# A change to a kernel

A Trainium2 kernel in raw Bass. Each change is traced through the code before it is run; then its result is given, and at the end why.

## The inputs

From the reference program:

~~~python
D_MODEL = 1024
BATCH = 1
SEQ = 512
DEPTH = 2
N_META = 16
BLOCK = 128
A_HEADS = 8
A_HEAD_DIM = 64
IDX_HEADS = 8
IDX_DIM = 64
TOPK_MAX = 256
N_BUCKETS = 32
MAX_DISTANCE = 128
B_HEADS = 4
B_QK_DIM = 128
B_V_DIM = 256
ROPE_BASE = 10000.0
C_HEADS = 16
C_HEAD_DIM = 64
D_FF = 2816
CONV_WIDTH = 3
EPS = 1e-6
A_Q = A_HEADS * A_HEAD_DIM
A_IQ = IDX_HEADS * IDX_DIM
B_QK = B_HEADS * B_QK_DIM
B_V = B_HEADS * B_V_DIM
EVEN_SPLITS = [A_Q, A_Q, A_Q, A_IQ, IDX_DIM, IDX_HEADS, B_QK, B_QK, B_V, B_V]
EVEN_IN = sum(EVEN_SPLITS)
EVEN_OUT = A_Q + B_V
C_W = C_HEADS * C_HEAD_DIM
ODD_IN = 3 * C_W
DEPTH_2 = 1
HEAD_DIM = 64
FOX_HEADS = 4
FOX_W = FOX_HEADS * HEAD_DIM
CONV_W = 256
CONV_K = 3
MLSTM_HEADS = 4
MLSTM_W = MLSTM_HEADS * HEAD_DIM
MLSTM_CHUNK = 64
SWA_Q_HEADS = 8
SWA_KV_HEADS = 2
SWA_W = SWA_Q_HEADS * HEAD_DIM
SWA_KV_W = SWA_KV_HEADS * HEAD_DIM
WINDOW = 128
Q_BLOCK = 128
REL_BUCKETS = 32
REL_MAX_DIST = 128
N_BRANCH = 4
IN_COLS = sum(SPLIT_SIZES)
def setup_inputs(seed=0):
    out = dict(first_inputs(seed))
    for name, value in second_inputs(seed + 1).items():
        if name != "x":
            out[name + "_2"] = value
    return out
def setup_inputs(seed=0):
    import zlib
    import numpy as np
    out = dict(_drawn_inputs(seed))
    spreads = {}
    factors = {'ffn_conv_b': 5.952,
     'fox_q_gain_2': 6.751,
     'fox_k_gain_2': 8.0,
     'mlstm_i_bias_2': 200.0,
     'mlstm_h_gain_2': 3.963,
     'swa_q_gain_2': 8.0,
     'swa_k_gain_2': 8.0,
     'swa_sinks_2': 171.665,
     'rel_bias_2': 2.968}
    for name, (base, spread) in spreads.items():
        noise = np.random.default_rng([zlib.crc32(name.encode()), seed]).standard_normal(out[name].shape)
        drawn = base * np.exp(spread * noise) if base else spread * noise
        out[name] = __import__('jax').numpy.asarray(drawn.astype(out[name].dtype))
    for name, factor in factors.items():
        out[name] = (out[name] * factor).astype(out[name].dtype)
    return out
~~~

## The kernel

This version passes the check below. Parts that the changes do not touch are left out, as marked.

~~~python
from contextlib import ExitStack, contextmanager
import numpy as np
import concourse.bass as bass
from concourse import mybir
F32 = mybir.dt.float32
F32R = mybir.dt.float32r
ALU = mybir.AluOpType
ACT = mybir.ActivationFunctionType
AX_X = mybir.AxisListType.X
P = 128
D = 1024
KB = D // P
META = 16
SEQ = 512
T1 = META + SEQ
LEAD = 4
# ... lines 17 to 44 left out
        self.sem, self.made, self.read = sem, Count(), {}
    def by(self, ins, k=1):
        ins.then_inc(self.sem, k)
        self.made.step(k)
# ... lines 49 to 52 left out
    def last(self, eng):
        eng.wait_ge(self.sem, self.made.value())
class Stage:
    def __init__(self, name, first, units, trips=1):
        self.name, self.first, self.units, self.trips = name, first, units, trips
        self.advance = units // 4 if trips > 1 else 0
        assert trips == 1 or units % 4 == 0
        self.end = first + units * trips
def make_plan():
    plan, at = {}, 0
    def add(name, units, trips=1):
# ... lines 64 to 68 left out
    add("b_v0", 4), add("b_q0", 2), add("b_k0", 2), add("b_g0", 4)
    add("b_q1", 2), add("b_k1", 2), add("b_v1", 4)
    add("a_out", 8), add("b_g1", 4)
    add("b_out", 4, 2)
    for l in range(3):
# ... lines 74 to 83 left out
        for c, (_, n) in enumerate(CHUNKS):
# ... lines 85 to 88 left out
PLAN = make_plan()
UNITS = PLAN["total"]
PARAMS = {}
def lay_params():
    at = 0
    for name, cols in (("g_mix0", 8), ("g_ffn0", 8), ("g_mix1", 8), ("g_ffn1", 8), ("g_final", 8), ("g_attn", 8),
                       ("g_ffn2", 8), ("gn", 8), ("conv0", 4 * FB), ("conv1", 4 * FB), ("conv2", 6), ("fq", 1),
                       ("fk", 1), ("sq", 1), ("sk", 1), ("mh", 2), ("rowbias", 1),
                       ("g_both", 8)):
        PARAMS[name] = (at, cols)
        at += cols
    return at
NPARAM = lay_params()
CONSTS = {"ident": (0, 128), "ones": (128, 128), "causal": (256, 512), "causalT": (768, 128)}
NCONST = 896
# ... lines 104 to 110 stand in the diff
        at += cols
    return at
NEXTRA = lay_extra()
# ... lines 114 to 117 left out
def program(nc, xT, w_all, params, consts, extra, sinks, relb1, relb2, scratch, out):
    ctx = ExitStack()
    with ctx:
        def sb(name, shape, dt=F32):
            return ctx.enter_context(nc.sbuf_tensor(name, shape, dt))
        def sem(name):
            return ctx.enter_context(nc.semaphore(name))
        def signal(name):
            return Signal(sem(name))
        ps = ctx.enter_context(nc.psum_tensor("ps", [P, 8, 512], F32))
# ... lines 128 to 135 left out
        def moving(x, b, c0, c1):
            if len(x.shape) == 3:
                return x[:, b, c0:c1]
            h = c0 // (T1 // 2)
            return x[:, b, h, c0 - h * (T1 // 2):c1 - h * (T1 // 2)]
# ... lines 141 to 154 left out
        arena = sb("arena", [P, ARENA])
# ... lines 156 to 162 left out
        class Cut:
            def __init__(self, at=0, arena=arena):
                self.at, self.arena = at, arena
                self.end = 2 * YW if arena is Yf else ARENA
            def __call__(self, words, rows=P, **dims):
                v = self.arena[0:rows, self.at:self.at + words]
                self.at += words
                assert self.at <= self.end, self.at
# ... lines 171 to 176 left out
        split_ready = [sem(f"split_ready{j}") for j in range(4)]
        unit_done = [sem(f"unit_done{j}") for j in range(4)]
        acc_free = [sem(f"acc_free{j}") for j in range(4)]
# ... lines 180 to 185 left out
        y_ready = signal("y_ready")
        sq_made, sq_used, rms_sum, rms_std = (signal(n) for n in ("sq_made", "sq_used", "rms_sum", "rms_std"))
        n_hi = signal("n_hi")
# ... lines 189 to 198 stand in the diff
            "m_std", "mg_sum", "mg_hi", "memset_done", "stage_dve", "o_used", "row_done", "gain_both", "rs_first",
            "rs_mean", "rs_second", "gate_act", "row_bias", "out_gate", "u_made", "u_read", "mo_exp", "m_sq",
            "e_read", "m_h", "m_hi", "m_y", "m_lo", "ret_t", "ret_sum", "ret_sq", "ret_hi", "ret_y", "ret_lo",
# ... lines 202 to 208 left out
        def loop(eng, trips, counts):
            with eng.Fori(0, trips) as i:
# ... lines 211 to 215 left out
        def halves(T):
            return [(0, T // 2), (T // 2, T)] if T != T2 else [(0, T2)]
        def spans(T, b):
            return [(LEAD, T3)] if T == T3 and b >= 2 else halves(T)
# ... lines 220 to 224 left out
        def cols(ap, T):
            return ap.rearrange("p (h n) -> p h n", h=2) if T != T2 else ap
        def wait_evacuated(eng, stage):
            for j in range(4):
                eng.wait_ge(acc_free[j], (stage.end - j + 3) // 4)
# ... lines 230 to 236 left out
        def pe_first(pe, units, T, before=None, both=False):
# ... lines 238 to 243 left out
            for group in groups:
# ... lines 245 to 247 left out
                for stage, b in group[1]:
                    j, n = unit(stage, b)
                    if k == 0:
                        pe.wait_ge(split_ready[j], n)
# ... lines 252 to 270 left out
        def three_products(pe, bank, j, k, x, blk, first, last, T=T1):
# ... lines 272 to 276 left out
        def woven_group(pe, u, k, bank, before, x=None, last=KB - 1, T=T1):
            j, n = u % 4, u // 4 + 1
            if k == 0:
                pe.wait_ge(split_ready[j], n)
# ... lines 281 to 284 left out
        def woven_evac(v, u, bank, dst, scale=1.0):
# ... lines 286 to 296 left out
        def pe_units(pe, stage, T, src=None, blocks=tuple(range(KB)), groups=None, only=None, start=0, ready=None):
            sh, sl = src if src else normed(T)
            def body(i):
                for b in (range(stage.units) if only is None else only):
                    j, n = unit(stage, b, i)
                    pe.wait_ge(split_ready[j], n)
# ... lines 303 to 322 left out
        def evac_units(v, stage, T, dst, scale=1.0, only=None):
# ... lines 324 to 334 left out
        def evac_trip(v, stage, i, dst, n):
            for b in range(n):
                j, k = unit(stage, b, i)
                v.wait_ge(unit_done[j], k)
                v.tensor_tensor(dst[:, b], acc(j, T2), rs_view(T2), ALU.mult).then_inc(acc_free[j], 1)
# ... lines 340 to 350 left out
        def evac_act(act, stage, T, dst, func, only=None):
# ... lines 352 to 368 left out
        def norm_views(T, both=False):
            cut = Cut()
            sq, total = cut(4 * T, a=4), cut(T)
# ... lines 372 to 386 left out
        def norm_act(act, stage, T, off, gain, first, then=None, both=False):
# ... lines 388 to 417 left out
        def norm_dve(v, stage, T, off, gain, first, both=False):
# ... lines 419 to 449 left out
        def first_views():
            cut = Cut()
# ... lines 452 to 477 left out
        def first_dve(v, gain):
            squares, total = first_views()
            xh, xl = normed(T1)
            def low(j):
                v.wait_ge(hi_split, j + 1)
                v.tensor_tensor(wl[:, j], raw[:, j], wh[:, j].bitcast(F32), ALU.subtract).then_inc(split_ready[j], 1)
# ... lines 484 to 502 left out
        def ffn_views(T, TU):
            cut = Cut()
            return cut(2 * (T + 2), a=2), cut(2 * TU, a=2), cut(2 * TU, a=2), cut(2 * TU, a=2)
        def ffn_act(act, l):
            T, TU = FFN_T[l]
            gs, c1, sg, t = ffn_views(T, TU)
# ... lines 509 to 534 left out
        def ffn_dve(v, l, off):
            T, TU = FFN_T[l]
            skip = T - TU
            gs, c1, sg, t = ffn_views(T, TU)
# ... lines 539 to 589 left out
        def ffn_pe(pe, l):
            T, TU = FFN_T[l]
# ... lines 592 to 597 left out
        def turn_pe(pe, jobs, between=None, base=6, first=0):
# ... lines 599 to 608 left out
        def flip_over(pe, dst, src, at=0):
# ... lines 610 to 628 left out
        def turn_copy(eng, who, jobs, scale=1.0, between=None, base=6, first=0, centred=None):
            c = turn_count.setdefault(who, [0, 0])
            for n, (_, copies) in enumerate(jobs, first):
                q = n % 2
                c[q] += 1
                if between:
                    between(n)
                if centred is not None and who == "act":
                    eng.wait_ge(turn_done[q].sem, c[q])
                    turn_out[q].by(centred_copy(eng, centred, jobs[n - first], q, base))
                if centred is not None or (who == "act") != (q == 0):
                    continue
                eng.wait_ge(turn_done[q].sem, c[q])
                for a, (rows, bank_cols, dst) in enumerate(copies):
                    src = ps[0:rows, base + q, bank_cols[0]:bank_cols[1]]
                    if len(dst.shape) == 3:
                        src = src.rearrange("p (a b) -> p a b", a=dst.shape[1])
                    if who == "act":
                        ins = eng.activation(dst, src, ACT.Copy, scale=scale)
                    else:
                        ins = eng.tensor_scalar(dst, src, scale, None, ALU.mult)
                    if a == len(copies) - 1:
                        turn_out[q].by(ins)
        def v_jobs(vT, V, T, nb):
            jobs = []
            for s in range(-(-T // P)):
                R = min(P, T - P * s)
                for b0 in range(0, nb, 4):
                    n = min(4, nb - b0)
                    jobs.append(([(vT[:, b0 + b, P * s:P * s + R], P * b) for b in range(n)],
                                 [(R, (0, P * n), V[0:R, s, P * b0:P * (b0 + n)])]))
            return jobs
# ... lines 661 to 698 left out
        def pairs_views(cut, tail, width=T1):
# ... lines 700 to 707 left out
        def pairs_pe(pe, cases, p, done=0, fill=None):
            N = len(cases)
            for n in range(N + 3):
                if fill:
                    fill(n, 0)
                if 0 <= n - 3 < N:
# ... lines 714 to 717 left out
                    if m >= banks:
                        pe.wait_ge(sig["p_lo"].sem, done + m + 1 - banks)
# ... lines 720 to 778 left out
                    sig["p_lo"].by(v.tensor_tensor(c["yl"], ps[:, sums_bank(done, m), 0:c["R"]], c["yh"].bitcast(F32),
                                                   ALU.subtract))
# ... lines 781 to 807 left out
        def dsa_views():
            cut = Cut()
# ... lines 810 to 816 left out
            V = cut(5 * 512, t=5)
# ... lines 818 to 825 left out
            vT, iwT = w(4 * T1, b=4), w(T1)[64:72]
            cap = tail(P)
            split = Cut(cut.at, arena_r)
            TBh, TBl, ident_r = split(2048), split(2048), split(P)
            cut = Cut(split.at)
# ... lines 831 to 932 left out
            def fill(n, part):
                if part and n in (20, 21):
                    u = PLAN["b_g0"].first
                    if n == 20:
                        pe.wait_ge(sig["p_logits"].sem, 20)
                    for k in range(4 * (n - 20), 4 * (n - 20) + 4):
                        woven_group(pe, u, k, G0_BANK[0], u - 1)
                if part:
                    return
                if n < 16:
                    u = BFILL + n // 2
                    for k in range(4 * (n % 2), 4 * (n % 2) + 4):
                        woven_group(pe, u, k, F_BANK, u - 1 if n >= 2 else u - 2)
                if n == 0:
                    pe.wait_ge(acc_free[(BFILL - 1) % 4], (BFILL - 1) // 4 + 1)
                if n == 16:
                    pe.wait_ge(acc_free[(BFILL + 7) % 4], (BFILL + 7) // 4 + 1)
            pairs_pe(pe, dsa_cases(d), d["p"], 0, fill)
        def dsa_act(act):
# ... lines 952 to 954 left out
            act.dma_start(d["cap"], extra[:, a:a + P]).then_inc(tables_landed.sem, 16)
# ... lines 956 to 978 left out
        def dsa_dve(v):
# ... lines 980 to 985 left out
            v.tensor_tensor(cols(d["iwT"], T1), w[64:72], r[64:72], ALU.mult).then_inc(acc_free[j], 1)
# ... lines 987 to 991 left out
                    dve.by(v.tensor_tensor(diag, diag, d["cap"], ALU.min))
# ... lines 993 to 1005 left out
            dst = [(d["vT"], 1.0), (d["q"], 64 ** -0.5), (d["k"], 1.0)]
            for tick in range(TICKS):
                if tick == 4:
                    tables_split(v, d["tables"]["hank"], *d["TBhl"])
                    v.wait_ge(tables_landed.sem, 16)
# ... lines 1011 to 1015 left out
                if tick in INDEX:
# ... lines 1017 to 1033 left out
                    elif m >= 8:
                        top_k(2, (0, 2, 4, 6, 8, 10, 12, 13)[m - 8], (2, 4, 6, 8, 10, 12, 13, 14)[m - 8])
                if tick in VTURN:
                    turn_copy(v, "dve", [dsa_v_jobs(d)[VTURN[tick]]], base=0, first=VTURN[tick])
                if tick % KB == KB - 1:
                    b = tick // KB
                    woven_evac(v, AFILL + b, a_bank(AFILL + b), dst[b // 4][0][:, b % 4, :], dst[b // 4][1])
# ... lines 1041 to 1045 left out
            def fill(n, part):
                if n % 2 and n < 16 and part == 0:
                    a, b = made[n // 2]
                    woven_evac(v, BFILL + n // 2, F_BANK, a[:, b, :])
            def between(n):
                if n < 3:
                    top_k(3, 11 + n, 12 + n)
                elif n < 16:
                    top_k(4, n - 2 if n > 3 else 0, n - 1)
            pairs_dve(v, dsa_cases(d), d["p"], 0, fill, between)
# ... lines 1056 to 1061 left out
        def ret_views():
            cut = Cut()
            q, k = cut(2 * T1, b=2), cut(2 * T1, b=2)
            vT1 = Cut(0)(4 * T1, b=4)
            AT = cut(2 * TRI, b=2)
            vT0 = Cut(5 * T1)(4 * T1, b=4)
# ... lines 1068 to 1082 stand in the diff
            else:
                names = [("a_out", 8, 4), ("b_g1", 4, KB)]
            return [(PLAN[n].first + b, k, ks) for n, units, ks in names for b in range(units) for k in range(ks)]
        def ret_block(g, i):
            return 4 * (1 - g) + i
        RET_LAST = PLAN["b_g1"].end - 1
        def ret_bank(u):
            a, b = u - PLAN["b_q1"].first, u - PLAN["a_out"].first
# ... lines 1091 to 1093 left out
        def ret_fill_pe(pe, u, k, ks):
            if ks == KB:
                a = u - PLAN["b_q1"].first
                before = PLAN["b_g0"].first + 2 + a if a < 2 else u - 2 if a < 4 else u - 1
                if u == RET_LAST:
                    if k == 0:
                        pe.wait_ge(sig["ret_std"].sem, 4)
                    before = u - 4
                woven_group(pe, u, k, ret_bank(u), before)
            else:
                before = u - 2 if u > PLAN["a_out"].first else PLAN["b_v1"].end - 4
# ... lines 1105 to 1108 left out
        def ret_fill_dve(v, u, k, ks):
            if k < ks - 1:
                return
            d = ret_views()
            q1, k1 = d["qk"][1]
            for name, dst in (("b_q1", q1), ("b_k1", k1), ("b_v1", d["vT"][1]), ("b_g1", d["G"])):
                b = u - PLAN[name].first
                if 0 <= b < PLAN[name].units:
                    woven_evac(v, u, ret_bank(u), dst[:, b, :])
            b = u - PLAN["a_out"].first
            if 0 <= b < PLAN["a_out"].units:
                v.wait_ge(unit_done[u % 4], u // 4 + 1)
# ... lines 1121 to 1139 stand in the diff
            q, k = d["qk"][g]
            R = KEYTILE[s][1]
            if n >= 2:
                pe.wait_ge(sig["ret_a"].sem, 12 * g + n - 1)
            sig["ret_s"].by(pe.matmul(ps[0:R, n % 2, 0:c1 - c0], k[:, hh, P * s:P * s + R], q[:, hh, c0:c1],
                                      start=True, stop=True))
        def ret_av(pe, d, g, i):
            hh, b = i // 2, i % 2
            bank = R_OUT + 2 * b
            if b == 0:
                pe.wait_ge(sig["ret_a"].sem, 12 * g + 6 * hh + 6)
            if 4 * g + i >= 2:
                pe.wait_ge(sig["ret_t"].sem, 4 * g + i - 1)
            for s in range(5):
                for h, (h0, h1) in enumerate(halves(T1)):
                    c0 = max(P * s, h0)
                    if c0 < h1:
                        a, R = TILE_AT[s] + c0 - P * s, KEYTILE[s][1]
                        mm = pe.matmul(ps[:, bank + h, c0 - h0:264], d["V"][0:R, s, 256 * hh + P * b:256 * hh + P * b + P],
                                       d["AT"][0:R, hh, a:a + h1 - c0], start=(s == 0), stop=(s == (2, 4)[h]),
                                       skip_group_check=True)
            sig["ret_o"].by(mm)
        def ret_var(pe, d, g, hh):
            pe.wait_ge(sig["ret_sum"].sem, 2 * g + hh + 1)
            if hh == 0:
                pe.wait_ge(sig["ret_a"].sem, 12 * g + 12)
            else:
                pe.wait_ge(sig["ret_std"].sem, 2 * g + 1)
            for h, (c0, c1) in enumerate(halves(T1)):
# ... lines 1169 to 1200 stand in the diff
            fill(2)
            turned_all(pe, "pe")
            pe.wait_ge(sig["rot_done"].sem, 4 * g + 4)
            if g:
                pe.wait_ge(tables_landed.sem, RET_TABLES[1])
            for n in range(12):
                ret_score(pe, d, g, n)
                fill(2)
# ... lines 1209 to 1216 stand in the diff
            fill(2)
            ret_var(pe, d, g, 0)
            fill(6)
            ret_av(pe, d, g, 2)
            fill(2)
            ret_av(pe, d, g, 3)
# ... lines 1223 to 1237 stand in the diff
            sig["ret_sq"].by(act.activation(cols(d["sq"][:, i % 2], T1), ps[:, bank:bank + 2, 0:264], ACT.Square))
        def ret_root(act, d, g, hh):
            act.wait_ge(sig["ret_var"].sem, 2 * g + hh + 1)
            if g or hh:
                act.wait_ge(sig["ret_t"].sem, 4 * g + 2 * hh)
            rsqrt(act, sig["ret_std"], cols(d["sd"], T1), ps[:, 0:2, 0:264], eps[:, 0:1], 1 / 256)
# ... lines 1244 to 1247 left out
        def ret_silu(act, d, hh):
            for b in (2 * hh, 2 * hh + 1):
                u = PLAN["b_g1"].first + b
                act.wait_ge(acc_free[u % 4], u // 4 + 1)
# ... lines 1252 to 1258 stand in the diff
            evac_act(act, PLAN["b_g0"], T1, d["G"], ACT.Silu)
        def ret_act(act, g, fill):
            d = ret_views()
            act.preload_act_table_set("natural_log_exp_and_others")
            if g:
                act.wait_ge(sig["ret_a"].sem, 12)
                a = EXTRA["decay"][0] + 2 * T1
                act.dma_start(d["decay"].rearrange("p b t -> p (b t)"), extra[:, a:a + 2 * T1])\
                   .then_inc(tables_landed.sem, 16)
            turn_copy(act, "act", v_jobs(d["vT"][g], d["V"], T1, 4), between=lambda n: fill(2), base=0, centred=d)
# ... lines 1269 to 1290 left out
        def ret_a(v, d, g, n):
            hh, s, c0, c1 = RET_PIECES[n]
            v.wait_ge(sig["ret_s"].sem, 12 * g + n + 1)
            R, a = KEYTILE[s][1], TILE_AT[s] + c0 - P * s
            sig["ret_a"].by(v.tensor_tensor(d["AT"][0:R, hh, a:a + c1 - c0], ps[0:R, n % 2, 0:c1 - c0],
                                            d["decay"][0:R, hh, c0 - P * s:c1 - P * s], ALU.mult))
        def ret_sum(v, d, g, hh):
            v.wait_ge(sig["ret_sq"].sem, 4 * g + 2 * hh + 2)
            sig["ret_sum"].by(v.tensor_tensor(d["sq"][:, 0], d["sq"][:, 0], d["sq"][:, 1], ALU.add))
        def ret_norm(v, d, g, hh):
            v.wait_ge(sig["ret_std"].sem, 2 * g + hh + 1)
            if 2 * g + hh:
                v.wait_ge(sig["ret_lo"].sem, 4 * g + 2 * hh)
            for b in range(2):
                bank = R_OUT + 2 * b
                sig["ret_t"].by(v.tensor_tensor(cols(d["t"][:, b], T1), ps[:, bank:bank + 2, 0:264],
                                                cols(d["sd"], T1), ALU.mult))
            sig["ret_t"].last(v)
# ... lines 1309 to 1320 left out
        def ret_first_dve(v):
            d = ret_views()
            for n in range(4):
# ... lines 1324 to 1337 stand in the diff
                v.wait_ge(tables_landed.sem, RET_TABLES[1])
# ... lines 1339 to 1344 stand in the diff
            fill(8)
            ret_y(v, d, g, 0)
            ret_sum(v, d, g, 1)
            fill(4)
            ret_lo(v, d, g, 0)
            ret_norm(v, d, g, 1)
# ... lines 1351 to 1360 stand in the diff
        def b_out_pe(pe):
            y = (YBLK[T1](Yh), YBLK[T1](Yl))
            st = PLAN["b_out"]
            free = [(acc_free[(RET_LAST - 1) % 4], (RET_LAST - 1) // 4 + 1), (sig["ret_t"].sem, 7), (sig["ret_t"].sem, 8),
                    (sig["ret_std"].sem, 4)]
            for ks in (range(4), range(4, 6), range(6, 8)):
                pe.wait_ge(sig["ret_lo"].sem, ks[-1] + 1)
                for b in range(4):
                    u = st.first + b
                    for k in ks:
                        j = u % 4
                        if k == 0:
                            pe.wait_ge(split_ready[j], u // 4 + 1)
# ... lines 1374 to 1392 left out
        CQK = PLAN["c_qk"]
# ... lines 1394 to 1397 left out
        def stick_views():
            cut = Cut()
            V = cut(5 * 1024, t=5)
            start = cut(T1 + META)
            vT = Cut(cut.at)(8 * T1, b=8)
            keep, rest = [], []
            for w in STEP_WIDTH:
                keep.append(cut(2 * w + 112))
# ... lines 1406 to 1422 left out
        def out_group(pe, b, k, i=0):
            st = PLAN["c_out"]
            j, n = unit(st, b, i)
            if k == 0:
                pe.wait_ge(split_ready[j], n)
# ... lines 1428 to 1431 left out
            if i == 0:
                pe.wait_ge(sig["oT_lo"].sem, k + 1)
# ... lines 1434 to 1463 left out
        def stick_av(pe, d, m):
            b, x = m // 3, m % 3
            pe.wait_ge(sig["a_copied"].sem, m + 1)
            if x == 0 and b:
                pe.wait_ge(sig["oT_lo"].sem, b)
            for t, tiles in STEP_AV[x]:
                c0, c1 = (0, LEAD) if t < 0 else (LEAD + P * t, LEAD + P * t + P)
# ... lines 1471 to 1497 left out
            def fill(k):
                for _ in range(k):
                    work, u, g = next(groups)
                    work(pe, u, g)
# ... lines 1502 to 1524 left out
        def stick_act(act):
# ... lines 1526 to 1528 left out
            act.dma_start(d["start"], extra[:, a:a + w]).then_inc(tables_landed.sem, 16)
            act.preload_act_table(ACT.Sigmoid)
            turn_copy(act, "act", v_jobs(d["vT"], d["V"], T1, 8),
                      between=lambda n: n == 5 and split_after(act, CQK, (0,)))
            split_after(act, CQK, (1,))
            for n in range(STEPS + 2):
# ... lines 1535 to 1547 left out
                if x == 1 and n >= 4:
                    act.wait_ge(sig["o_used"].sem, n - 1)
                    sig["oT_hi"].by(act.activation(rest_cols(Yh, b - 1), o_sums(slice(0, P), LEAD, T3), ACT.Copy))
# ... lines 1551 to 1569 left out
        def stick_dve(v):
            d = stick_views()
            evac_units(v, PLAN["c_v"], T1, d["vT"][:, :, ::-1], only=range(4))
            v.memset(d["V"][:, 4], 0.0)
            evac_units(v, PLAN["c_v"], T1, d["vT"][:, :, ::-1], only=range(4, 8))
            turn_copy(v, "dve", v_jobs(d["vT"], d["V"], T1, 8), between=lambda n: n == 4 and stick_evac(v, 0))
            stick_evac(v, 1)
            turned_all(v, "dve")
            for x, w in enumerate(STEP_WIDTH):
# ... lines 1579 to 1585 stand in the diff
                    stick_evac(v, 2 * (b + 1) + x - 1)
                if n < STEPS:
                    w, keep, rest = STEP_WIDTH[x], d["keep"][x], d["rest"][x]
                    v.wait_ge(sig["s_made"].sem, n + 1)
# ... lines 1590 to 1593 left out
                if x == 1 and n >= 4:
                    v.wait_ge(sig["oT_hi"].sem, b)
                    sig["oT_lo"].by(v.tensor_tensor(rest_cols(Yl, b - 1), o_sums(slice(0, P), LEAD, T3),
# ... lines 1597 to 1604 left out
        WOVEN = PLAN["woven"].first
# ... lines 1606 to 1614 left out
        def fill_dve(v, u, k):
            if k == KB - 1:
                dst, scale = fill_outs()[u - WOVEN]
                v.wait_ge(unit_done[u % 4], u // 4 + 1)
                src = ps[:, fill_bank(u), :]
                if scale == 1.0:
                    ins = v.tensor_tensor(dst, src, rs_view(T2), ALU.mult)
                else:
                    ins = v.scalar_tensor_tensor(out=dst, in0=src, scalar=scale, in1=rs_view(T2), op0=ALU.mult,
# ... lines 1624 to 1646 left out
        def part_pack(act, d, dst, at, row):
            for n, name in enumerate(("part_hi_r", "part_mid_r", "part_lo_r")):
                act.dma_start(dst[at + 4 * n:at + 4 * n + 4].bitcast(F32),
                              d[name][row:row + 4].bitcast(F32)).then_inc(parts_packed, 16)
        def b2_views():
# ... lines 1652 to 1665 left out
            for name, word0 in (("part_hi", 9216), ("part_mid", 15872), ("part_lo", 10240)):
                consts[name + "_r"] = at(word0, T2, where=arena_r)
            consts["part_rest"] = at(9728, T2)
            r = Cut(c.at, arena_r)
            consts.update(ident_r=r(P), causal_r=r(P))
# ... lines 1671 to 1673 left out
            return dict(
# ... lines 1675 to 1680 left out
                E=wide(3072, 2), AT=at(6144, 2048, a=2, h=2), dn=at(8192, T2), h=at(8704, T2), sq=at(9216, T2),
# ... lines 1682 to 1689 left out
        def hn_square(act, n, x, sq, ring):
            if n >= ring:
                act.wait_ge(sig["hn_sum"].sem, hn_base[ring] + n - ring + 1)
            sig["hn_sq"].by(act.activation(sq[:, n % ring], x, ACT.Square))
        def hn_sum(pe, n, sq, ring, bank):
# ... lines 1695 to 1697 left out
            sig["hn_sum"].by(pe.matmul(ps[:, bank + n % 2, :], b2_views()["blockones"], sq[:, n % ring], start=True,
# ... lines 1699 to 1705 left out
                  e / 64)
        def hn_apply(v, n, x, gain, rs, ring):
            v.wait_ge(sig["hn_std"].sem, hn_base[ring] + n + 1)
# ... lines 1709 to 1715 stand in the diff
            return [d["f_q"][:, 0], d["f_q"][:, 1], d["f_k"][:, 0], d["f_k"][:, 1]]
        def fox_cases(d):
            cases = []
# ... lines 1719 to 1743 left out
        def fox_fill(fill):
            return lambda n, part: fill((5, 0)[part] if n < FOX_STEPS else (0, 3 - (n == FOX_STEPS + 2))[part])
        def fox_pe(pe, fill):
# ... lines 1747 to 1752 left out
            pe.wait_ge(tables_landed.sem, TB1 + 16 * len(CONSTS2) + 16)
            turn_pe(pe, v_jobs(d["f_vT"], d["f_V"], T2, 2), lambda n: fill(1))
# ... lines 1755 to 1762 left out
            pe.wait_ge(parts_packed, 6 * 16)
# ... lines 1764 to 1770 left out
        def fox_act(act, fill):
# ... lines 1772 to 1774 left out
            for name in CONSTS2:
                a, n = EXTRA[name]
                dst = d[name]
                act.dma_start(dst, extra[0:dst.shape[0], a:a + n]).then_inc(tables_landed.sem, 16)
            act.dma_start(d["sink"], bass.AP(tensor=sinks.tensor, offset=0, ap=[[0, P], [1, 8]]))\
               .then_inc(tables_landed.sem, 16)
# ... lines 1781 to 1794 left out
            act.wait_ge(tables_landed.sem, TB1 + 16 * len(CONSTS2) + 16)
# ... lines 1796 to 1824 left out
            act.wait_ge(parts_packed, 6 * 16)
# ... lines 1826 to 1829 left out
            def between(n, part):
                more(n, part)
                if n == 1 and part:
                    sig["part_lo"].take(act, "act")
                    part_pack(act, d, d["m_parts_r"], 0, 0)
                if n == 2 and part:
                    act.wait_ge(acc_free[(WOVEN + 1) % 4], (WOVEN + 1) // 4 + 1)
                    sig["mo_exp"].by(act.activation(d["mo"], d["mo"], ACT.Exp, scale=-1.0))
                if n == 6 and part:
                    sig["mo_den"].take(act, "act")
                    acts.by(act.activation(d["mo"], d["mo"], ACT.Ln))
                    acts.last(act)
                    sig["mo_done"].by(act.activation(d["mo"], d["mo"], ACT.Exp, scale=-1.0))
            pairs_act(act, fox_cases(d), fox_pairs(d), DSA_STEPS, between)
        def fox_dve(v, fill):
# ... lines 1845 to 1876 left out
            def between(n):
                if n == 0:
                    part_lo(v, d, 4)
                x = X[:, n, META:META + T2]
                sig["stage_dve"].by(v.scalar_tensor_tensor(out=x, in0=x, scalar=param("g_final", n), in1=first_rs(),
                                                           op0=ALU.mult, op1=ALU.mult))
                if n == 4:
                    sig["mo_exp"].take(v, "dve")
                    sig["mo_den"].by(v.tensor_scalar(d["mo"], d["mo"], CAP, 1.0, ALU.min, ALU.add))
# ... lines 1886 to 1913 left out
        def mlstm_pe(pe, fill):
            d = b2_views()
            pe.wait_ge(sig["p_lo"].sem, DSA_STEPS + FOX_STEPS)
            pe.wait_ge(parts_packed, 9 * 16)
# ... lines 1918 to 2030 left out
        def mlstm_dve(v, fill):
            d = b2_views()
            v.wait_ge(tables_landed.sem, TB1 + 16 * len(CONSTS2) + 16)
# ... lines 2034 to 2080 left out
        def swa_fill(fill, last=None):
# ... lines 2082 to 2099 left out
        def swa_act(act, fill):
# ... lines 2101 to 2110 left out
            def between(n, part):
                more(n, part)
                if n in (6, 11) and part:
                    b = n // 6 - (n == 6)
                    sig["cv_tmp"].take(act, "act")
                    sig["cv_hi"].by(act.activation(YBLK[T2](Yh)[:, 2 + b], d["cc"][:, b], ACT.Copy))
# ... lines 2117 to 2137 left out
        def swa_dve(v, fill):
# ... lines 2139 to 2146 left out
            def between(n):
                if n < 10:
                    conv_op(v, d, n)
                if n in (8, 13):
                    conv_lo(v, d, n // 13)
# ... lines 2152 to 2157 left out
        def merge_first(pe, i):
            j, n = unit(PLAN["outs0"], 0)
            if i == 0:
                pe.wait_ge(sig["p_logits"].sem, DSA_STEPS + FOX_STEPS + SWA_STEPS)
                pe.wait_ge(split_ready[j], n)
# ... lines 2163 to 2170 left out
        def merge_pe(pe):
            d = b2_views()
            pe.wait_ge(sig["p_lo"].sem, DSA_STEPS + FOX_STEPS + SWA_STEPS)
# ... lines 2174 to 2207 left out
        def merge_dve(v):
            d = b2_views()
            t, MG = d["t"], d["MG"]
            for i in range(4):
# ... lines 2212 to 2219 left out
                for mm in range(2):
                    for a, (b, bank) in enumerate(((mm, 0), (mm, 1), (2 + mm, 0), (2 + mm, 1))):
# ... lines 2222 to 2244 left out
        def _(sp):
            def load(u, j):
                sp.dma_start(raw[:, j].rearrange("p k c -> p (k c)"),
                             w_all[bass.ds(u, 1)].rearrange("a p c -> (a p) c")).then_inc(raw_landed[j], 16)
            sp.dma_start(par[:, :], params).then_inc(par_landed, 16)
            xs = xT.rearrange("(b p) t -> p b t", p=P)
            for q in range(4):
# ... lines 2252 to 2261 stand in the diff
                j, n = unit(last, b)
                sp.wait_ge(acc_free[j], n)
            sp.dma_start(blocks[:, 0:4], X[:, 0:4, META:META + T2]).then_inc(out_stored, 16)
            for b in range(4):
                j, n = unit(last, b, 1)
                sp.wait_ge(acc_free[j], n)
                sp.dma_start(blocks[:, 4 + b], X[:, 4 + b, META:META + T2]).then_inc(out_stored, 16)
            sp.wait_ge(out_stored, 5 * 16)
        @block.gpsimd
        def _(pool):
            pool.memset(eps[:, 0:1], EPS).then_inc(pool_zero, 1)
            pool.memset(eps[:, 1:2], 64 * EPS).then_inc(pool_zero, 1)
            def split_lo(i):
                for j in range(4):
                    pool.wait_ge(hi_split, i * 4 + (j + 1))
                    pool.tensor_tensor(wl[:, j], raw[:, j],
                                       wh[:, j].bitcast(F32), ALU.subtract).then_inc(split_ready[j], 1)
            pool.memset(still(), 0.0).then_inc(pool_zero, 1)
            with pool.Fori(1, UNITS // 4) as i:
# ... lines 2281 to 2350 left out
def bucket(n):
# ... lines 2352 to 2354 left out
    return np.where(n < 16, n, np.minimum(large, 31))
def const_arrays():
# ... lines 2357 to 2359 left out
    def put(a, table, name, v):
        at = table[name][0]
        a[:v.shape[0], at:at + v.shape[1]] = v
    put(c, CONSTS, "ident", (p == f).astype(np.float32))
    put(c, CONSTS, "ones", np.ones((P, P), np.float32))
    put(c, CONSTS, "causal", np.concatenate([np.zeros((P, 384)), np.where(f > p, NEG, 0.0)], 1))
    put(c, CONSTS, "causalT", np.where(p > f, NEG, 0.0))
    put(e, EXTRA, "cap", np.where(f <= p, CAP, -CAP))
    put(e, EXTRA, "blockones", (p // 64 == f // 64).astype(np.float32))
# ... lines 2369 to 2380 stand in the diff
    put(e, EXTRA, "decay", np.concatenate(decay, 1))
    part = np.arange(24)[:, None]
    put(e, EXTRA, "selneg", np.concatenate([np.where(part[0:12] % 4 == h, -1.0, 0.0) * np.ones((12, P))
                                            for h in range(4)], 1))
    row, pair = np.arange(68)[:, None], np.concatenate([np.arange(P) // 64, np.arange(P) // 64 + 2])[None, :]
    put(e, EXTRA, "sele", np.where(part % 4 == pair, -1.0, 0.0))
    put(e, EXTRA, "selu", np.where(row == 64 + np.arange(4)[None, :], 1.0, np.where(row == 32 + np.arange(4)[None, :],
# ... lines 2388 to 2392 left out
    put(e, EXTRA, "onehot1", (hot.astype(np.float32) - (b == 31))[:, back])
    valid = ((dist >= 0) & (dist < 128))[None, :]
    put(e, EXTRA, "onehot2", np.concatenate([hot & valid, ~valid], 0).astype(np.float32)[:, back])
    return c, e
def lay_weights(a):
    wide = np.zeros((UNITS, P, KB, P), np.float32)
    at = [0]
    def put(cols_):
        k = -(-cols_.shape[0] // P)
        wide[at[0], :, 0:k, 0:cols_.shape[1]] = cols_.reshape(k, P, cols_.shape[1]).transpose(1, 0, 2)
        at[0] += 1
    def many(w, c0, n):
        for m in range(n):
            put(w[:, c0 + P * m:c0 + P * m + P])
# ... lines 2407 to 2415 left out
    put(w[:, 2048:2120])
# ... lines 2417 to 2437 left out
    first = np.concatenate([a["w_fox_out_2"][0], a["w_conv_out_2"][0]], 0)
# ... lines 2439 to 2447 left out
def lay_small(a):
    par = np.zeros((P, NPARAM), np.float32)
    def put(name, v):
        at = PARAMS[name][0]
        par[:v.shape[0], at:at + v.shape[1]] = v
# ... lines 2453 to 2488 left out
~~~

## The check

Each version is built for the chip and then run in the instruction-level simulator with its race detector on. The run must end, and the outputs must be finite and agree with the reference within bounds. A version can fail by a data race, a semaphore race, a deadlock, NaN or inf, wrong values, a read of memory that it has not written, or a refusal by the build. The simulator fills memory that was never written with NaN and refuses most reads of bytes that still belong to an earlier tile.

## Change 1, to the kernel above

~~~diff
--- before.py
+++ after.py
@@ -104,7 +104,7 @@
 EXTRA = {}
 def lay_extra():
     at = 0
-    for name, cols in (("cap", 128), ("blockones", 128), ("stickstart", 544), ("rot", 128),
+    for name, cols in (("cap", 128), ("blockones", 128), ("stickstart", 544),
                        ("cos", 528), ("sin", 528), ("decay", 4 * 528), ("selneg", 512), ("onehot1", 384),
                        ("onehot2", 384), ("sele", 256), ("selu", 4)):
         EXTRA[name] = (at, cols)
@@ -189,10 +189,10 @@
         tables_landed = signal("tables_landed")
         out_stored = sem("out_stored")
         b_landed, v_written = sem("b_landed"), sem("v_written")
-        parts_packed = sem("parts_packed")
+        parts_packed, halves_swapped = sem("parts_packed"), sem("halves_swapped")
         sig = {n: signal(n) for n in (
             "g_conv", "g_silu", "prod_hi", "cv_tmp", "cv_hi", "cv_lo", "idx", "idx_relu", "idx_added", "z_made",
-            "e_made", "oT_hi", "oT_lo", "rot_made", "rot_done", "ret_s", "ret_a", "ret_o", "ret_var", "ret_std",
+            "e_made", "oT_hi", "oT_lo", "rot_done", "ret_s", "ret_a", "ret_o", "ret_var", "ret_std",
             "hn_sq", "hn_sum", "hn_std", "hn_done", "v_made", "v_copied", "tb_copied", "tb_lo", "idx_dup",
             "idx_dup_read", "p_scores", "p_lo", "p_logits", "p_exp", "p_scaled", "p_turned", "p_copied", "p_av",
             "p_hi", "row_log", "row_scan", "bc_made", "bc_copied", "m_w", "m_wd", "m_s", "m_a", "m_o", "m_ss",
@@ -1068,15 +1068,16 @@
             V, G = cut(5 * 512, t=5), cut(4 * T1, b=4)
             cos, sin, decay, rt = cut(T1), cut(T1), cut(2 * T1, b=2), cut(T1)
             q1, k1 = cut(2 * T1, b=2), cut(2 * T1, b=2)
-            sq, t, sums, rot = cut(2 * T1, b=2), cut(2 * T1, b=2), cut(4, q=2), cut(P)
+            sq, t, sums, swap = cut(2 * T1, b=2), cut(2 * T1, b=2), cut(4, q=2), cut(T1)
             sd = Cut(YW + KB * T1, Yf)(T1)
             return dict(qk=((q, k), (q1, k1)), vT=(vT0, vT1), AT=AT, V=V, G=G, cos=cos, sin=sin, decay=decay, rt=rt,
-                        sq=sq, t=t, sums=sums, rot=rot, sd=sd)
+                        sq=sq, t=t, sums=sums, swap=swap, sd=sd)
         R_FILL, R_OUT = 2, 4
         RET_PIECES = [(hh, *p) for hh in range(2) for p in PIECES]
-        RET_TABLES = (16 + 64, 16 + 80)
-        ROT_BANK = (0, 6, 0, 6)
-        ROT_LATE = (0, 6, 6, 6)
+        RET_TABLES = (16 + 48, 16 + 64)
+        SWAP_AHEAD_OF = {PLAN["b_g0"].first + 8: [(0, 0), (0, 1)], PLAN["b_g0"].first + 9: [(0, 2)],
+                         PLAN["b_g0"].first + 10: [(0, 3)]}
+        SWAP_AHEAD_OF.update({PLAN["b_q1"].first + 8 + n: [(1, n)] for n in range(4)})
         def ret_groups(g):
             if g == 0:
                 names = [("b_q1", 2, KB), ("b_k1", 2, KB), ("b_v1", 4, KB)]
@@ -1121,19 +1122,25 @@
                 x = cols(X[:, b, :], T1)
                 bank = ret_bank(u)
                 v.tensor_tensor(x, ps[:, bank:bank + 2, 0:264], x, ALU.add).then_inc(acc_free[u % 4], 1)
-        def rot_pe(pe, d, g, n, bank):
-            x = d["qk"][g][n // 2][:, n % 2, :]
-            for h, (c0, c1) in enumerate(halves(T1)):
-                mm = pe.matmul(ps[:, bank + h, 0:c1 - c0], d["rot"], x[:, c0:c1], start=True, stop=True)
-            sig["rot_made"].by(mm)
-        def rot_dve(v, d, g, n, bank):
-            x = d["qk"][g][n // 2][:, n % 2, :]
-            dve.by(v.tensor_tensor(d["rt"], x, d["cos"], ALU.mult))
+        def rot_rows(d, g, n):
+            return d["qk"][g][n // 2][:, n % 2, :]
+        def swap_halves(sp, g, n):
+            d, x = ret_views(), rot_rows(ret_views(), g, n)
+            u = PLAN[("b_q0", "b_q1")[g]].first + n
+            sp.wait_ge(acc_free[u % 4], u // 4 + 1)
+            if 4 * g + n:
+                sp.wait_ge(sig["rot_done"].sem, 4 * g + n)
+            else:
+                sp.wait_ge(sig["p_lo"].sem, 20)
+            for a, b in ((0, 64), (64, 0)):
+                sp.dma_start(d["swap"][a:a + 64], x[b:b + 64]).then_inc(halves_swapped, 16)
+        def rot_cos(v, d, g, n):
+            dve.by(v.tensor_tensor(d["rt"], rot_rows(d, g, n), d["cos"], ALU.mult))
+        def rot_sin(v, d, g, n):
+            v.wait_ge(halves_swapped, 32 * (4 * g + n + 1))
+            dve.by(v.tensor_tensor(d["swap"], d["swap"], d["sin"], ALU.mult))
             dve.last(v)
-            v.wait_ge(sig["rot_made"].sem, 4 * g + n + 1)
-            dve.by(v.tensor_tensor(cols(x, T1), ps[:, bank:bank + 2, 0:264], cols(d["sin"], T1), ALU.mult))
-            dve.last(v)
-            sig["rot_done"].by(v.tensor_tensor(x, d["rt"], x, ALU.add))
+            sig["rot_done"].by(v.tensor_tensor(rot_rows(d, g, n), d["rt"], d["swap"], ALU.add))
             sig["rot_done"].last(v)
         def ret_score(pe, d, g, n):
             hh, s, c0, c1 = RET_PIECES[n]
@@ -1169,32 +1176,18 @@
                 mm = pe.matmul(ps[:, h, 0:264], ones, d["sq"][:, 0, c0:c1], start=True, stop=True)
             sig["ret_var"].by(mm)
         def ret_first_pe(pe):
-            d = ret_views()
             u = PLAN["b_g0"].first
             pe.wait_ge(sig["p_lo"].sem, 20)
-            for n in range(4):
-                for k in range(KB if n < 3 else 0):
+            for n in range(3):
+                for k in range(KB):
                     woven_group(pe, u + n + 1, k, G0_BANK[n + 1], u + n - 1)
-                if n == 0:
-                    pe.wait_ge(tables_landed.sem, RET_TABLES[0])
-                if n >= 2:
-                    pe.wait_ge(sig["rot_done"].sem, n - 1)
-                rot_pe(pe, d, 0, n, ROT_BANK[n])
-        ROT_TURN = {1: 2, 3: 3}
         def ret_pe(pe, g, fill):
             d = ret_views()
             fill(4)
-            if g == 0:
-                pe.wait_ge(sig["rot_done"].sem, 3)
-            else:
-                pe.wait_ge(sig["rot_done"].sem, 5)
+            if g:
                 pe.wait_ge(sig["ret_std"].sem, 2)
                 pe.wait_ge(acc_free[(PLAN["b_v1"].end - 1) % 4], (PLAN["b_v1"].end - 1) // 4 + 1)
             def between(n):
-                if g and n in ROT_TURN:
-                    m = ROT_TURN[n]
-                    pe.wait_ge(sig["rot_done"].sem, 4 + m)
-                    rot_pe(pe, d, 1, m, ROT_LATE[m])
                 if n < 4:
                     fill(2)
             turn_pe(pe, v_jobs(d["vT"][g], d["V"], T1, 4), between, base=0)
@@ -1209,8 +1202,6 @@
                 if n in (8, 10):
                     if g == 0 and n == 8:
                         wait_evacuated(pe, PLAN["b_g0"])
-                    if g == 0 and n == 10:
-                        pe.wait_ge(sig["rot_done"].sem, 4)
                     if g and n == 8:
                         pe.wait_ge(acc_free[(PLAN["a_out"].end - 2) % 4], (PLAN["a_out"].end - 2) // 4 + 1)
                     ret_av(pe, d, g, (n - 8) // 2)
@@ -1223,15 +1214,7 @@
             fill(4)
             ret_var(pe, d, g, 1)
             fill(4)
-            for n in range(4):
-                if g == 0 and n < 2:
-                    if n == 0:
-                        pe.wait_ge(sig["ret_std"].sem, 2)
-                        pe.wait_ge(acc_free[(PLAN["b_k1"].end - 1) % 4], (PLAN["b_k1"].end - 1) // 4 + 1)
-                    elif n == 1:
-                        pe.wait_ge(sig["ret_t"].sem, 4)
-                    rot_pe(pe, d, 1, n, ROT_LATE[n])
-                fill(2)
+            fill(8)
         def ret_square(act, d, g, i):
             act.wait_ge(sig["ret_o"].sem, 4 * g + i + 1)
             bank = R_OUT + 2 * (i % 2)
@@ -1252,7 +1235,7 @@
                 sig["gate_act"].by(act.activation(d["G"][:, b, :], d["G"][:, b, :], ACT.Silu))
         def ret_first_act(act):
             d = ret_views()
-            for name, dst, n in (("cos", d["cos"], T1), ("sin", d["sin"], T1), ("rot", d["rot"], P),
+            for name, dst, n in (("cos", d["cos"], T1), ("sin", d["sin"], T1),
                                  ("decay", d["decay"].rearrange("p b t -> p (b t)"), 2 * T1)):
                 a = EXTRA[name][0]
                 act.dma_start(dst, extra[:, a:a + n]).then_inc(tables_landed.sem, 16)
@@ -1324,14 +1307,11 @@
                 woven_evac(v, PLAN["b_g0"].first + n, G0_BANK[n], d["G"][:, n, :])
                 if n == 0:
                     v.wait_ge(tables_landed.sem, RET_TABLES[0])
-                rot_dve(v, d, 0, n, ROT_BANK[n])
+                rot_cos(v, d, 0, n)
+                rot_sin(v, d, 0, n)
         def ret_dve(v, g, fill):
             d = ret_views()
-            def between(n):
-                fill(2)
-                if g and n - 1 in ROT_TURN:
-                    rot_dve(v, d, 1, ROT_TURN[n - 1], ROT_LATE[ROT_TURN[n - 1]])
-            turn_copy(v, "dve", v_jobs(d["vT"][g], d["V"], T1, 4), between=between, base=0, centred=d)
+            turn_copy(v, "dve", v_jobs(d["vT"][g], d["V"], T1, 4), between=lambda n: fill(2), base=0, centred=d)
             fill(4)
             turned_all(v, "dve")
             if g:
@@ -1339,6 +1319,10 @@
             for n in range(12):
                 ret_a(v, d, g, n)
                 fill(2)
+                if g == 0 and n % 3 == 0:
+                    rot_cos(v, d, 1, n // 3)
+                if g == 0 and n % 3 == 2:
+                    rot_sin(v, d, 1, n // 3)
             ret_sum(v, d, g, 0)
             fill(2)
             ret_norm(v, d, g, 0)
@@ -1351,10 +1335,7 @@
             fill(4)
             if g == 0:
                 ret_y(v, d, g, 1)
-            for n in range(4):
-                if g == 0 and n < 2:
-                    rot_dve(v, d, 1, n, ROT_LATE[n])
-                fill(2)
+            fill(8)
             if g:
                 ret_y(v, d, g, 1)
             ret_lo(v, d, g, 1)
@@ -1579,7 +1560,7 @@
                 v.memset(d["keep"][x][:, 2 * w:2 * w + 112], 0.0)
                 dve.by(v.memset(d["rest"][x][:, 0:1], 0.0))
             dve.last(v)
-            v.wait_ge(tables_landed.sem, 16 + 80 + 16)
+            v.wait_ge(tables_landed.sem, 16 + 64 + 16)
             for n in range(STEPS + 2):
                 b, x = n // 3, n % 3
                 if x and b + 1 < PAIRS:
@@ -1709,7 +1690,7 @@
             sig["hn_done"].by(v.scalar_tensor_tensor(out=x, in0=x, scalar=gain, in1=rs[:, n % ring], op0=ALU.mult,
                                                      op1=ALU.mult))
         hn_base = {2: 0, 1: 4}
-        TB1 = 16 + 80 + 16
+        TB1 = 16 + 64 + 16
         CONSTS2 = ("blockones", "selneg", "sele", "selu")
         DSA_STEPS, FOX_STEPS, SWA_STEPS = 20, 8, 16
         def fox_items(d):
@@ -2252,10 +2233,19 @@
                 load(q, q)
                 sp.dma_start(X[:, 2 * q:2 * q + 2, :], xs[:, 2 * q:2 * q + 2, :]).then_inc(x_landed[q], 16)
             sp.dma_start(cst[:, :], consts).then_inc(cst_landed, 16)
-            with sp.Fori(1, UNITS // 4) as i:
-                for j in range(4):
-                    sp.wait_ge(split_ready[j], i * 1)
-                    load(i * 4 + j, j)
+            first, end = min(SWAP_AHEAD_OF) // 4, max(SWAP_AHEAD_OF) // 4 + 1
+            for part in (range(1, first), range(first, end), range(end, UNITS // 4)):
+                if part.start == first:
+                    for u in range(4 * first, 4 * end):
+                        for g, n in SWAP_AHEAD_OF.get(u, ()):
+                            swap_halves(sp, g, n)
+                        sp.wait_ge(split_ready[u % 4], u // 4)
+                        load(u, u % 4)
+                else:
+                    with sp.Fori(part.start, part.stop) as i:
+                        for j in range(4):
+                            sp.wait_ge(split_ready[j], i * 1)
+                            load(i * 4 + j, j)
             last = PLAN["ffn2_down2"]
             blocks = out.rearrange("(b p) t -> p b t", p=P)
             for b in range(4):
@@ -2369,12 +2359,11 @@
     begin = np.where(np.arange(T1)[None, :] == P - p, 1.0, 0.0)
     lead = np.where(np.arange(META)[None, :] == np.maximum(LEAD - p, 0), 1.0, 0.0)
     put(e, EXTRA, "stickstart", np.concatenate([begin, lead], 1))
-    put(e, EXTRA, "rot", np.where(p == f + 64, -1.0, 0.0) + np.where(p + 64 == f, 1.0, 0.0))
     half = 64
     inv = (1.0 / (np.float32(10000.0) ** (np.arange(half, dtype=np.float32) / half))).astype(np.float32)
     ang = (np.arange(T1, dtype=np.float32)[:, None] * inv[None, :]).astype(np.float64).T
     put(e, EXTRA, "cos", np.concatenate([np.cos(ang)] * 2, 0))
-    put(e, EXTRA, "sin", np.concatenate([np.sin(ang)] * 2, 0))
+    put(e, EXTRA, "sin", np.concatenate([-np.sin(ang), np.sin(ang)], 0))
     diff = np.arange(T1)[None, :] - p
     decay = [np.where(diff >= 0, np.exp(np.maximum(diff, 0) * np.log(1.0 - 2.0 ** (-5.0 - h))), 0.0) * P ** -0.5
              for h in range(4)]
~~~

### Trace

1. The diff in order.
- `EXTRA` loses `rot`.
- Semaphore `halves_swapped` is new and `rot_made` goes.
- In `ret_views`, `rot` (128 words) becomes `swap` (528 words), the last cut.
- `RET_TABLES` becomes (64, 80), and `SWAP_AHEAD_OF` replaces the rot banks.
- `rot_pe`/`rot_dve` become `swap_halves` (SP DMAs) plus `rot_cos` and `rot_sin` (DVE).
- PE loses the rot matmuls and their waits in `ret_first_pe` and `ret_pe`.
- ACT loads three tables first.
- DVE rotates g=1 inside the g=0 score loop.
- Two literals become 16+64+16.
- SP's load loop is cut into three parts.
- `sin` gets a negative upper half.

2. Mathematics. The old matrix gave out[f] = -x[f+64] for f<64 and x[f-64] above. The DMAs put x[64:128] into swap[0:64] and x[0:64] into swap[64:128]. Multiplying by [-sin, sin] and adding `x*cos` gives the same rotation. All operands are full-width SBUF rows starting at partition 0. The DMAs are plain copies from SP, partition in dim 0, so they are legal.

3. Table counts. One load precedes (16). Cos, sin and decay bring it to 64 = 16+48. The g=1 decay brings it to 80, the stick start to 96 = 16+64+16, and `TB1` equals 96. The counts agree with the printed waits. Any literal in unprinted lines cannot be judged.

4. Does `halves_swapped` allow mixed counts? Swap m issues two DMAs (+32) after `rot_done >= m`. DVE makes rot_done m only after waiting for 32*m. At m=0 the wait is 32, at m=4 it is 160, at m=7 it is 256, each the full sum of everything issued. No partial completion of a later pair can meet an earlier wait.

5. Orders on `swap` and x. SP reads x after `acc_free` of its own unit (b_q0+n covers q0, q0, k0, k0; b_q1+n likewise). The next DMA writes `swap` after the previous `rot_done`, whose instruction was its last reader. The final add overwrites x after both DMAs landed, and after `dve.last`, which covers `rot_cos` reading x. The first DMA waits `p_lo >= 20`, the end of the DSA pairs, which the PE prologue also used before reuse.

6. Space. Printed cuts after q and k run AT, V, G, cos, sin, decay, rt, q1, k1, sq, t, sums, swap. The view grows by 400 words (1600 bytes) and `assert self.at <= self.end` guards it. `TRI` and `ARENA` are not printed, so the total cannot be formed. `part_mid` at 15872+512 shows that the arena reaches at least 16384.

7. SP loop cover. The plan order is b_g0 (4), b_q1 (2), b_k1 (2), b_v1 (4), a_out. Keys are b_g0+8, +9, +10 and b_g0+12 to +15, all distinct. The parts cover units 4 to 4*first-1, 4*first to 4*end-1, and the rest. The straight part waits `split_ready[u % 4] >= u//4`, the same as `i * 1`. `part.start == first` matches only the middle part. No load is lost or doubled.

8. Can SP hold back a weight that the rotation needs? Swaps (0,0) and (0,1) stand before b_v1's first load. `rot_done >= 1` needs b_g0 unit 0 evacuated, already loaded. (0,2) and (0,3) need b_g0 units 1 and 2. (1,0) stands before a_out+0 and needs b_q1 unit 0. (1,1) needs rot_done 5, (1,2) 6, (1,3) 7. These come at DVE score trips 2, 5 and 8.

9. Fill counts for those trips. DVE runs 10 groups in the turn and 4 after, so 14 before trip 0; PE runs 4+8+2 = 14. After trip n the count is 14+2(n+1). Trip 2 reaches 20, trip 8 reaches 32, trip 11 reaches 38. b_v1 covers groups 32 to 63, so no a_out weight is needed before rot_done 8. ACT's split order is unprinted, but slot reuse puts a_out+0's split after b_v1 unit 0 (group 39). No cycle appears.

10. Are q1 and k1 there for `rot_cos(1, m)`? Unit 0 evacuates at group 7 (turn), unit 1 at 15 (trip 0 fill), k1 unit 0 at 23 (trip 4), k1 unit 1 at 31 (trip 8 fill). Readers are at trips 0, 3, 6 and 9. Every write precedes its read in DVE program order.

11. Same-engine read after write needs more than program order. Trip 3: `rot_sin(1,0)` at trip 2 did `dve.last` after the unit 1 evacuation. Trip 6: `rot_sin(1,1)` at trip 5 follows group 23. Trip 9: `rot_sin(1,2)` follows the trip 8 fill. Those three are closed.

12. Trip 0 is different. `rot_cos(1,0)` reads q1 unit 0 with no printed DVE completion wait since group 7. `turned_all` waits on ACT copies in the centred case, and PE first waits on that unit's `acc_free` at group 16. Between write and read stand at least the group 15 evacuation and `ret_a(0)`. The Trainium skill's VectorE page reports that one intervening DVE op removed the stale read in its measurement, which is not a semaphore order. `woven_evac` and `turned_all` bodies are left out, so this stays open as the largest race risk.

13. Removed PE waits. `rot_done >= 3` before g=0 turns also implied b_g0 units 0 to 2 evacuated. The first fill's `before = b_g0.first + 2` still does that. Banks 0/1 for turns lie behind `p_lo >= 20`. At trip 10, `rot_done >= 4` was for bank 6, no longer used by rot, and it is already taken before the scores. For g=1, `ret_std >= 2` still guards banks 0/1, and `rot_done >= 8` still precedes the scores. The tail waits on ret_std, b_k1 and ret_t 4 guarded only the rot matmuls, as far as printed lines show; `fill(8)` keeps the group total.

14. Overlays. vT1 lies over q and k of g=0. Its first write is group 39, after `ret_a(11)` waited for the last score, and the g=0 swaps ended earlier. `rt` is reused by g=1 after `rot_done.last`. In the score loop no printed function else touches `rt` or `swap`.

15. Weighing. Counts, loads, swaps and bank guards close. Open are the q1 unit 0 read at trip 0 and the unseen arena limit. The riskiest new access is the SP DMA into `swap`, closed by `sp.wait_ge(sig["rot_done"].sem, 4 * g + n)` and the wait for 32*(4g+n+1). The forecast is a pass, with a data race as the main alternative.

Verdict before the run: it passes the check (chance of passing: 66 in 100).

### Result

The version failed with a data race.

~~~text
RaceCondition: Single-core race (core 0)
READ(arena) without proper synchronization with prior op WRITE(arena) which is DVE instruction #390, but this READ is only synchronized with DVE instructions through #389.
Prior Instruction I-15063 : DVE TensorTensor wait:S[unit_done1]>=8 out=[dt.float32@arena_set+12144:[[17040, 128], [1, 528]]] in=[dt.float32@ps_set+2048:[[4096, 128], [512, 2], [1, 264]], dt.float32@Yf_set+4224:[[10240, 128], [1, 528]]] op=AluOpType.mult  update:S[acc_free1]++1
Current Instruction I-15070 : DVE TensorTensor out=[dt.float32@arena_set+11616:[[17040, 128], [1, 528]]] in=[dt.float32@arena_set+12144:[[17040, 128], [1, 528]], dt.float32@arena_set+9504:[[17040, 128], [1, 528]]] op=AluOpType.mult  update:S[dve_chain]++1
~~~

## Trying a fix

Step 12 found it. Instruction #390 evacuates b_q1 unit 0 to arena offset 12144, and `rot_cos(v, d, 1, 0)` reads it with DVE known complete only through #389. The repair needs a completion wait: `acc_free[u % 4]` at `u // 4 + 1`, here `acc_free1` at 8.

~~~diff
--- before.py
+++ after.py
@@ -1321,4 +1321,6 @@
                 fill(2)
                 if g == 0 and n % 3 == 0:
+                    u = PLAN["b_q1"].first + n // 3
+                    v.wait_ge(acc_free[u % 4], u // 4 + 1)
                     rot_cos(v, d, 1, n // 3)
                 if g == 0 and n % 3 == 2:
~~~

Each `rot_cos` of g=1 now waits for the evacuation that wrote its own row, the same count that `swap_halves` takes on SP. The four evacuations stand earlier on DVE, so no deadlock follows. The next increments of these semaphores come from b_v1, later on DVE, so the counts cannot race. The arena limit is settled: rows are 17040 words. A later race in the g=1 swaps or in left-out lines remains possible. Chance of passing: 84 in 100.

The patched version passed the check.

The run confirms that completion order was what the read lacked, and it shows no further fault; the patched version was not run on a chip. The patch is a cure and keeps the early g=1 rotation. For `n` = 3, 6 and 9 its wait repeats the order that step 11 found, and no run tested those three trips without it. It takes back no part of the change.

## Why change 1 failed

The checker's rule, from the message, is that a read must be synchronized with the write even on the same engine; order on the queue is not enough. Before the change, `sig["ret_t"].last(v)` in `ret_norm` came before `rot_dve` for g=1, n=0 and gave that order.

On a chip harm is unlikely. The Trainium skill's VectorE page says that the DRAIN does not make such a read safe, yet two ops intervene here.

The trace in hindsight. Step 12 found the exact pair and then left it open, calling one intervening DVE op "not a semaphore order". Step 15 listed it as open and still forecast a pass. It also called the SP DMA into `swap` the riskiest new access, although step 12 had named this read the largest race risk. The error was to let a chip measurement and unprinted bodies outweigh the missing wait.

Before the run, `ret_fill_pe` already showed, as step 12 noted, that PE first waits for unit 29 at group 16. That is after the score that `ret_a(0)` waits for and after group 15, which the next evacuation waits for, so in the printed code no path through PE gave the order.

The moved read was the clue. Step 13 lists removed PE waits, but no step asks which DVE wait had stood in front of the read at its old place.

Step 6's open total can now be formed: from `q1` at 12144 the cuts end at 16900, within the row of 17040 words. Step 11's reasons for the other trips hold in the printed code, but the runs do not test them: the failing run stopped at trip 0, and the patched version waits before every `rot_cos` of g=1.

To carry over. When a read moves earlier in raw Bass, find in front of it a semaphore wait that cannot pass before the write that fed it has completed, or, if both are on one engine, such a wait or an explicit drain between them, and ask which wait at the old place gave that order. Intervening instructions may spare the chip but do not satisfy this race detector.
